# A change to a kernel

A Trainium2 kernel in raw Bass. Each change is traced through the code before it is run; then its result is given, and at the end why.

## The inputs

From the reference program:

~~~python
D_MODEL = 1024
BATCH = 1
SEQ = 512
DEPTH = 2
LRU_WIDTH = D_MODEL
LRU_BLOCKS = 8
LRU_BLOCK = LRU_WIDTH // LRU_BLOCKS
CONV_WIDTH = 4
LRU_C = 8.0
FOX_HEADS = 16
FOX_HEAD_DIM = D_MODEL // FOX_HEADS
FOX_WIDTH = FOX_HEADS * FOX_HEAD_DIM
FOX_BLOCK = 128
MLSTM_HEADS = 8
MLSTM_HEAD_DIM = D_MODEL // MLSTM_HEADS
MLSTM_WIDTH = MLSTM_HEADS * MLSTM_HEAD_DIM
MLSTM_CHUNK = 64
N_BRANCHES = 3
PEER_HEADS = 8
PEER_TOPK = 16
N_KEYS = 128
N_EXPERTS = N_KEYS * N_KEYS
PEER_QDIM = 256
PEER_HALF = PEER_QDIM // 2
PEER_BLOCK = 64
NORM_EPS = 1e-6
IN_SIZES = (LRU_WIDTH, 3 * FOX_WIDTH, FOX_HEADS, 3 * MLSTM_WIDTH, 2 * MLSTM_HEADS, MLSTM_WIDTH, N_BRANCHES * D_MODEL)
IN_COLS = LRU_WIDTH + 3 * FOX_WIDTH + FOX_HEADS + 3 * MLSTM_WIDTH + 2 * MLSTM_HEADS + MLSTM_WIDTH + N_BRANCHES * D_MODEL
kernel_name = 'hybrid_rglru_fox_mlstm_peer'
~~~

The reference program's inputs, by name, type and shape:

~~~text
x: float32 [1, 512, 1024]
norm1_w: float32 [2, 1024]
w_in: float32 [2, 1024, 11296]
lru_conv_w: float32 [2, 4, 1024]
lru_conv_b: float32 [2, 1024]
lru_wa: float32 [2, 8, 128, 128]
lru_ba: float32 [2, 1024]
lru_wx: float32 [2, 8, 128, 128]
lru_bx: float32 [2, 1024]
lru_lambda: float32 [2, 1024]
fox_fgate_b: float32 [2, 16]
mlstm_igate_b: float32 [2, 8]
mlstm_fgate_b: float32 [2, 8]
mlstm_norm_w: float32 [2, 1024]
merge_gate_b: float32 [2, 3072]
w_br_lru: float32 [2, 1024, 1024]
w_br_fox: float32 [2, 1024, 1024]
w_br_mlstm: float32 [2, 1024, 1024]
w_out: float32 [2, 1024, 1024]
norm2_w: float32 [2, 1024]
peer_wq: float32 [2, 1024, 2048]
peer_subkeys1: float32 [2, 128, 128]
peer_subkeys2: float32 [2, 128, 128]
peer_u: float32 [2, 16384, 1024]
peer_v: float32 [2, 16384, 1024]
final_norm_w: float32 [1024]
~~~

## The kernel

This version passes the check below. Parts that the changes do not touch are left out, as marked.

~~~python
from contextlib import ExitStack
from itertools import chain
import concourse.bass as bass
from concourse import mybir
import numpy as np
F32 = mybir.dt.float32
F32R = mybir.dt.float32r
I32 = mybir.dt.int32
U32 = mybir.dt.uint32
ALU = mybir.AluOpType
ACT = mybir.ActivationFunctionType
AX = mybir.AxisListType
ds = bass.ds
P = 128
SEQ = 512
# ... lines 16 to 20 left out
FOX_H, FOX_D = 16, 64
ML_H, ML_D = 8, 128
# ... lines 23 to 34 left out
NROW = ML_H + FOX_H
# ... lines 36 to 40 left out
NCHUNK = N_KEYS
# ... lines 42 to 45 left out
KEPT = 2
SPILLED = NCHUNK // 4 - KEPT
# ... lines 48 to 76 left out
class Count:
    def __init__(self, sem, plan, credit=0):
        self.sem, self.plan, self.credit, self.start = sem, plan, credit, {}
        n = 0
        for phase, (iters, per) in plan.items():
            self.start[phase] = n
            n += iters * per
        self.total = n
    def at(self, L, phase, i, n):
        return L * self.total + i * self.plan[phase][1] + (self.start[phase] + n + self.credit)
# ... lines 87 to 120 left out
def build(nc, x_in, w_stream, w_lru, pvec, nrows, fnorm, u_tab, v_tab, out):
    g_spill = nc.dram_tensor("g_spill", (NCHUNK // 4, P, 4 * ND), F32).ap()
    w_spill = nc.dram_tensor("w_spill", (NB, P, NCHUNK * WB), F32).ap()
    with ExitStack() as ctx:
        def sb(name, shape, dt=F32):
            return ctx.enter_context(nc.sbuf_tensor(name, shape, dt))
        def sem(name):
            return ctx.enter_context(nc.semaphore(name))
        bank = [ctx.enter_context(nc.psum_tensor(f"bank{b}", [P, SEQ], F32)) for b in range(2)]
# ... lines 130 to 133 left out
        vg = sb("vg", [P, 2 * KC, SEQ])
        hn_at = nc.sbuf_base
        hn = sb("hn", [P, TT, D])
        big_at = nc.sbuf_base
        big = sb("big", [P, 2 * KC, SEQ])
        att_at = nc.sbuf_base
        att = sb("att", [P, 8192])
# ... lines 141 to 143 left out
        x = sb("x", [P, TT, D])
# ... lines 145 to 150 left out
        xT = sb("xT", [P, KC, SEQ], F32R)
        junk = nc.alloc_sbuf_tensor_at("junk", [P, KC, SEQ], F32, offset=xT_at)
        w_hi = [sb(f"w_hi{b}", [P, D], F32R) for b in range(2)]
        w_lo = [sb(f"w_lo{b}", [P, D], F32R) for b in range(2)]
        ring = [sb(f"ring{s}", [P, D]) for s in range(4)]
        pv = sb("pv", [P, PV_KEPT])
        nwb = sb("nwb", [P, D])
        yT = big[:, 0:KC, :]
        merged = big[:, KC:2 * KC, :]
        bflat = big[:, :, :].rearrange("p a n -> p (a n)")
# ... lines 161 to 171 stand in the diff
        iota_i = sb("iota_i", [P, TOPK], I32)
        iota_f = sb("iota_f", [P, TOPK])
        stat = sb("stat", [P, 6, TT])
        nwc = sb("nwc", [P, 2, KC])
        hb = sb("hb", [P, 5 * KC])
        nsp = sb("nsp", [P, KC])
        hnw = sb("hnw", [P, KC])
        lp = sb("lp", [P, 3, KC])
        first_expert = sb("first_expert", [P, 1])
        iota_k = sb("iota_k", [P, N_KEYS])
        iota_ki = sb("iota_ki", [P, N_KEYS], I32)
        rows = og[0:NROW, 0:5, :]
        cum = og[0:NROW, 5, :]
        g_row = og[0:ML_H, 6, :]
        G_row = og[0:ML_H, 7, :]
# ... lines 187 to 194 stand in the diff
        f_row = floor[0:NROW, 0, :]
        i_row = floor[0:ML_H, 1, :]
        pickw = floor[:, 0, 0:P]
        lruw = att[:, 6656:6656 + 8 * P].rearrange("p (s g n) -> p s g n", s=4, g=2)
        wgate = att[:, 7680:7680 + KC * GATES]
        gt = [att[:, 6656 + j * SEQ:6656 + (j + 1) * SEQ] for j in range(2)]
        mtmp = att[:, 7680:7680 + SEQ]
# ... lines 202 to 205 left out
        TH = qk
        sc = att[:, 0:1024].rearrange("p (a n) -> p a n", a=2)
        pr = att[:, 1024:2048].rearrange("p (a n) -> p a n", a=2)
        pT = att[:, 2048:3072].rearrange("p (a n) -> p a n", a=2)
        cb = att[:, 3072:4096].rearrange("p (a n) -> p a n", a=2)
        ytok = att[:, 4096:4608].rearrange("p (t n) -> p t n", t=TT)
        nmax, rsum, rinv = (floor[:, 0, 16 * n:16 * n + 16] for n in range(3))
        E = att[:, 0:4096].rearrange("p (a s n) -> p a s n", a=2, s=4)
        gb = att[:, 4096:4608]
        gdm = att[:, 4608:5120].rearrange("p (s n) -> p s n", s=4)
        em = att[:, 5120:6144].rearrange("p (a n) -> p a n", a=2)
        hh = att[:, 6144:7168].rearrange("p (a n) -> p a n", a=2)
        sq = att[:, 7168:8192].rearrange("p (a n) -> p a n", a=2)
# ... lines 219 to 231 left out
        eqb = att[:, 1024:2048]
        tv = att[:, 2048:2176].rearrange("p (h n) -> p h n", h=PEER_H)
        pick = att[:, 2432:2816].rearrange("p (a k) -> p a k", a=3)
        e1, e2, wts = (pick[:, n, :] for n in range(3))
        wts_s = att[:, 2816:2944]
        actv = att[:, 2944:3072]
        gact = att[:, 3072:3200]
        coef = att[:, 3200:3328]
        ssum = att[:, 3328:3336]
        posu = att[:, 3336:3464].bitcast(U32)
        vflat = vg[:, :, :].rearrange("p a n -> p (a n)")
        wst_at = [vflat[:, 4096:8192], att[:, 4096:8192]]
# ... lines 244 to 246 left out
        hot = [qk[:, 2 * b:2 * b + 2, :].rearrange("p z (t n) -> p z t n", n=N_KEYS) for b in range(2)]
# ... lines 248 to 254 left out
        gin = [qk[:, :, :].rearrange("p a n -> p (a n)")[:, 0:4 * ND].rearrange("p (s n) -> p s n", s=4),
               bflat[:, 0:4 * ND].rearrange("p (s n) -> p s n", s=4)]
        cf = [att[:, n * ND:(n + 1) * ND] for n in range(2)]
# ... lines 258 to 262 left out
        def dcol(buf, at):
            return buf[:, ds(at, 1)]
        subk = pcol("sub", 0, 2 * P).rearrange("p (a n) -> p a n", a=2)
        x_loaded = sem("x_loaded")
        fnw_loaded = sem("fnw_loaded")
        consts_ready = sem("consts_ready")
        pool_step = sem("pool_step")
        params_ready = sem("params_ready")
        wgate_ready = sem("wgate_ready")
        nw_loaded = sem("nw_loaded")
        lruw_ready = sem("lruw_ready")
        w_ready = [sem(f"w_ready{s}") for s in range(4)]
        proj_done = sem("proj_done")
        g_ready = [sem(f"g_ready{q}") for q in range(NG)]
        g_stored = [sem(f"g_stored{s}") for s in range(4)]
# ... lines 278 to 286 left out
        drained_sem = [sem(f"drained{b}") for b in range(8)]
        drained = [Count(drained_sem[s], {p: (n, 1) for p, n in DRAINS.items()}, 1) for s in range(4)]
        work = [dict(N1=(1, 1), G=(1, int(b == 0)), LRU=(2, 2), COLS=(1, int(b == 3)),
                     FQ=(4, (8, 8, 16, 22)[b]), MQ=(4, (4, 4, 6, 6)[b]), N2=(1, 1), WQ=(4, 1),
# ... lines 291 to 314 left out
        y_hi_ready = Count(sem("y_hi_ready"), dict(LRU=(2, 1), FQ=(4, 2), MQ=(4, 1), MC=(4, 1)))
        y_lo_ready = Count(sem("y_lo_ready"), dict(LRU=(1, 2), FQ=(4, 1), MQ=(4, 1), MC=(4, 1)))
# ... lines 317 to 324 left out
        la_ready = Count(sem("la_ready"), dict(LRU=(2, 1)))
        ea_ready = Count(sem("ea_ready"), dict(LRU=(2, 2)))
        q_ready = Count(sem("q_ready"), dict(LRU=(2, 1)))
# ... lines 328 to 334 stand in the diff
        gdm_ready = Count(sem("gdm_ready"), dict(MQ=(4, 2)))
        dec_ready = Count(sem("dec_ready"), dict(MQ=(4, 8)))
        wts_ready = Count(sem("wts_ready"), dict(MQ=(4, 8)))
# ... lines 338 to 358 left out
        dve_step = Count(sem("dve_step"), dict(
            P=(1, 17), GE=(1, 1), LRU=(1, 32), G=(1, 22), FQ=(4, 16), MQ=(4, 6),
            WQ=(3, 82)))
# ... lines 362 to 365 left out
        def stand(eng):
            eng.sem_inc(waits_taken, 1)
# ... lines 368 to 379 left out
        def drnd(L, phase, i):
            return L * NDRAIN + i + DRAIN0[phase]
# ... lines 382 to 389 left out
        def _(sp):
# ... lines 391 to 416 left out
            def store_gelu(L, i, s):
                sp.wait_ge(drained_sem[s], drnd(L, "UE", i) + 2)
                sp.dma_start(g_spill[ds(i, 1), :, s * ND:(s + 1) * ND].rearrange("o p n -> (o p) n"), gst[s])\
                    .then_inc(g_stored[s], 16)
# ... lines 421 to 423 left out
            def load_weights(i, q):
                sp.dma_start(win[q].rearrange("p b i t -> p b (i t)"),
                             w_spill[0:NB - 1, :, ds(4 * WB * i, 4 * WB)].rearrange("b p n -> p b n")).then_inc(w_loaded[q], 16)
            with sp.Fori(0, DEPTH) as L:
# ... lines 428 to 474 left out
                for s in range(2):
                    sp.wait_ge(split_ready.sem, split_ready.at(L, "UE", ROUNDS["UE"] - 1, s + 3))
                    load_value(L, SPILLED + 1, s)
# ... lines 478 to 480 left out
                for s in range(2, 4):
                    sp.wait_ge(proj_done, slots_done(L, "VE", 1, s - 3))
                    load_value(L, SPILLED + 1, s)
                for s in range(4):
                    sp.wait_ge(g_stored[s], 16 * SPILLED * (L + 1) + 16)
                stand(sp)
# ... lines 487 to 506 left out
        def _(pool):
            nc.gpsimd.memset(ident[:, :], 0.0).then_inc(pool_step, 1)
            nc.gpsimd.memset(mask_q[:, :], 0.0).then_inc(pool_step, 1)
            nc.gpsimd.memset(mask_k[:, :], 0.0).then_inc(pool_step, 1)
            nc.gpsimd.memset(ones[:, :], 1.0).then_inc(pool_step, 1)
# ... lines 512 to 518 stand in the diff
                                    base=0, pattern=[[-1, P]], channel_multiplier=1).then_inc(consts_ready, 1)
            nc.gpsimd.affine_select(out=mask_k[:, :], in_=mask_k[:, :], compare_op=ALU.is_ge, fill=-NEG,
                                    base=0, pattern=[[1, P]], channel_multiplier=-1).then_inc(consts_ready, 1)
# ... lines 522 to 531 stand in the diff
                stand(pool)
                nc.gpsimd.indirect_dma_start(
                    out=grow[n % NG], out_offset=None, in_=table,
# ... lines 535 to 544 left out
            def split_parts(b, src, n, L, ph, i, k):
                stand(pool)
                nc.gpsimd.tensor_tensor(w_hi[b][:, 0:n], src, ones[:, 0:1].to_broadcast([P, n]), ALU.mult)\
# ... lines 548 to 557 left out
                    pool.wait_ge(proj_done, slots_done(L, ph, i, s - 1))
                    split_parts(s % 2, ring[s][:, :], D, L, ph, i, s)
            def split_rounds(L, ph):
                with pool.Fori(0, ROUNDS[ph]) as i:
                    split_round(L, ph, i)
            with pool.Fori(0, DEPTH) as L:
                pool.wait_ge(wgate_ready, 16 * L + 16)
                pool.wait_ge(proj_done, slots_done(L, "LRU", 0, 0))
                split_parts(1, wgate, KC * GATES, L, "G", 0, 0)
                split_round(L, "LRU", 0, (0,))
                pool.wait_ge(filled[4].sem, filled[4].at(L, "G", 0, 1))
                stand(pool)
# ... lines 570 to 577 stand in the diff
                forget_rows(0)
                split_rounds(L, "FV")
                split_rounds(L, "MA")
                with pool.Fori(0, 3) as i:
                    split_round(L, "FQ", i)
                    pool.wait_ge(filled[7].sem, filled[7].at(L, "FQ", i, LAST_C + 1))
                    stand(pool)
                    forget_rows(i + 1)
                split_rounds(L, "MV")
# ... lines 587 to 594 stand in the diff
                stand(pool)
                gate_rows(0)
                split_round(L, "MQ", 0, (2, 3))
                for i in range(1, 4):
                    pool.wait_ge(filled[6].sem, sums(filled, L, f"G{i - 1}1"))
                    pool.wait_ge(filled[7].sem, sums(filled, L, f"M{i - 1}1"))
                    stand(pool)
# ... lines 602 to 627 left out
        def _(pe):
            for b in range(8):
                pe.sem_inc(drained_sem[b], 1)
            pe.wait_ge(consts_ready, 5)
# ... lines 632 to 679 left out
            def project(L, ph, i, s, x, order=None):
                pe.wait_ge(split_ready.sem, split_ready.at(L, ph, i, s + 1))
                pe.wait_ge(drained_sem[s], drnd(L, ph, i) + 1)
# ... lines 683 to 685 left out
            def project_beside(L, ph, i, x, step, slots=range(4)):
                for s in slots:
                    pe.wait_ge(split_ready.sem, split_ready.at(L, ph, i, s + 1))
                    pe.wait_ge(drained_sem[s], drnd(L, ph, i) + 1)
# ... lines 690 to 698 left out
            def tokens_beside(L, ph, i, hi, lo, step):
                for s in range(4):
                    pe.wait_ge(split_ready.sem, split_ready.at(L, ph, i, s + 1))
                    n = 0
                    for t in range(TT):
                        if s == 0:
                            pe.wait_ge(drained_sem[t], drnd(L, ph, i) + 1)
# ... lines 706 to 716 left out
            def project_tokens(L, ph, i, hi, lo):
                for s in range(4):
# ... lines 719 to 721 left out
                    for t in range(TT):
                        if s == 0:
                            pe.wait_ge(drained_sem[t], drnd(L, ph, i) + 1)
# ... lines 725 to 748 left out
            with pe.Fori(0, DEPTH) as L:
# ... lines 750 to 754 left out
                def gate_products(i, slots=range(4)):
                    pe.wait_ge(lruw_ready, 32 * L + (16 * i + 16))
                    for s in slots:
                        pe.wait_ge(drained_sem[s], drnd(L, "LRU", i) + 2)
# ... lines 759 to 776 left out
                merge(L, "MA", y_hi_lru, ("LRU", 0, 2))
                pe.wait_ge(rows_ready.sem, rows_ready.at(L, "G", 0, 3))
                fill_wait(7, L, "COLS", 0, 0)
                stand(pe)
                for t in range(TT):
                    mm = nc.tensor.transpose(bank[7][:, t * ML_H:(t + 1) * ML_H], g_row[:, t * P:(t + 1) * P],
# ... lines 783 to 789 stand in the diff
                        beside = tokens_beside(L, "MV", 0, of_tile(xT), xl_of_tile, 2)
                    pe.wait_ge(sel_ready.sem, sel_ready.at(L, "FQ", i, 1))
                    n6 = n7 = 0
                    for (kind, u), dense in zip(fox_steps(), fox_beside()):
                        t, h = u % 4, u // 4
                        b = 4 + u % 2
# ... lines 796 to 802 stand in the diff
                        elif kind == "S":
                            pp, hp = h // 2, h % 2
                            if u in (0, 8):
# ... lines 806 to 814 stand in the diff
                            fill_wait(6, L, "FQ", i, n6)
                            for kb in range(t + 1):
                                mm = nc.tensor.transpose(bank[6][:, kb * P:(kb + 1) * P],
                                                         pr[:, u % 2, kb * P:(kb + 1) * P], ident[:, :])
                            mm.then_inc(filled[6].sem, 1)
                            n6 += 1
                        elif kind == "V":
                            pe.wait_ge(drained_sem[6], drained[6].at(L, "FQ", i, u + 1))
                            fill_wait(7, L, "FQ", i, n7)
                            for kb in range(t + 1):
                                mm = nc.tensor.matmul(bank[7][:, 0:FOX_D], pT[:, u % 2, kb * P:(kb + 1) * P],
                                                      v_sb[:, kb, ds(4 * FOX_D * i + FOX_D * h, FOX_D)],
# ... lines 827 to 829 left out
                        else:
                            fill_wait(7, L, "FQ", i, n7)
                            for tt in range(TT):
                                mm = nc.tensor.transpose(bank[7][:, tt * P:(tt + 1) * P], ytok[:, tt, :], ident[:, :])
# ... lines 834 to 839 left out
                merge(L, "MB", y_hi, ("FQ", 3, 1))
# ... lines 841 to 844 left out
                    pe.wait_ge(drained_sem[FILL[name]], sums(drained, L, name) - 1)
                def spread(i, p):
                    def one(name, at):
# ... lines 848 to 854 stand in the diff
                def scores_of(i, p):
                    for s in (2 * p, 2 * p + 1):
                        pe.wait_ge(drained_sem[s], drnd(L, "MQ", i) + 2)
                    for s in range(TT):
                        b = 4 + s % 2
                        fill_wait(b, L, "MQ", i, 2 * p + s // 2)
                        nc.tensor.matmul(bank[b][:, 0:SEQ - s * P], qk[:, 2 * p + 1, s * P:(s + 1) * P],
                                         qk[:, 2 * p, s * P:SEQ], start=True, stop=True)\
# ... lines 863 to 870 left out
                                pe.wait_ge(wts_ready.sem, wts_ready.at(L, "MQ", i, 4 * p + s + 1))
# ... lines 872 to 877 left out
                    pe.wait_ge(ready.sem, ready.at(L, "MQ", i, p + 1))
                    sum_wait(name)
                    nc.tensor.matmul(bank[b][:, :], inv[:, :], src[:, p, :], start=True, stop=True)\
                        .then_inc(filled[b].sem, 1)
# ... lines 882 to 888 stand in the diff
                for i in range(4):
                    if i < 3:
                        beside = project_beside(L, "MQ", i + 1, x_parts(xl_mix), 6)
# ... lines 892 to 902 left out
                    dense()
                    mean(i, 0, f"h{i}0", hh, h_ready)
# ... lines 905 to 911 stand in the diff
                    mean(i, 1, f"h{i}1", hh, h_ready)
                    dense()
# ... lines 914 to 923 left out
                def last_heads():
                    def terms(s, chunks):
                        parts = y_parts(y_hi)
                        for c in chunks:
                            for w, part in ((w_hi, 0), (w_lo, 0), (w_hi, 1)):
                                mm = nc.tensor.matmul(bank[s][:, :], w[s % 2][:, c * P:(c + 1) * P], parts(c)[part],
                                                      start=(c == 0 and w is w_hi and part == 0), stop=(c == KC - 1 and part == 1))
                        return mm
                    pe.wait_ge(y_lo_ready.sem, y_lo_ready.at(L, "MQ", 2, 1))
                    for s in range(2, 4):
                        pe.wait_ge(split_ready.sem, split_ready.at(L, "MC", 0, s + 1))
                        pe.wait_ge(drained_sem[s], drnd(L, "MC", 0) + 1)
                        terms(s, range(KC - 2))
                    pe.wait_ge(y_lo_ready.sem, y_lo_ready.at(L, "MQ", 3, 1))
                    for s in range(2, 4):
                        terms(s, (KC - 2,))
                    pe.wait_ge(y7_lo_ready.sem, y7_lo_ready.at(L, "MQ", 0, 1))
# ... lines 941 to 943 left out
                stand(pe)
# ... lines 945 to 954 left out
                with pe.Fori(0, 4) as i:
                    for s in range(4):
                        project(L, "WQ", i, s, query_parts, (0, 2, 4, 6, 1, 3, 5, 7) if s == 0 else None)
                    for s in range(4):
                        pe.wait_ge(drained_sem[s], drnd(L, "WQ", i) + 2)
# ... lines 960 to 966 left out
                def experts(i, s):
                    pe.wait_ge(hi_done.sem, hi_done.at(L, "UE", i, s + 1))
                    pe.wait_ge(drained_sem[(s + 2) % 4], drnd(L, "UE", i) + 1 + s // 2)
# ... lines 970 to 979 left out
                for s in range(2):
                    pe.wait_ge(drained_sem[s], drnd(L, "UE", 0) + 1)
# ... lines 982 to 1011 left out
                for s in range(4):
                    pe.wait_ge(drained_sem[s], drnd(L, "ACC", 0) + 1)
# ... lines 1014 to 1034 left out
                def last_values(i, s):
# ... lines 1036 to 1038 left out
                    for t in range(DENSE):
                        cols = slice(t * P, t * P + P)
                        terms = ((ch, w_hi), (cl, w_hi), (ch, w_lo))
                        for n, (cc, w) in enumerate(terms):
# ... lines 1043 to 1051 left out
                stand(pe)
# ... lines 1053 to 1056 left out
                    expert_values(last, s, False, False)
                last_values(last, 3)
        @block.scalar
# ... lines 1060 to 1065 stand in the diff
                nc.scalar.activation(junk[:, 2 * t + h, :], x[:, t, h * SEQ:(h + 1) * SEQ], ACT.Square, scale=D ** -0.5,
                                     accum_out=stat[:, 4 + h, t:t + 1]).then_inc(square_done.sem, 1)
            def square(ph, t):
# ... lines 1069 to 1071 left out
            def token_factors(L, ph, there):
# ... lines 1073 to 1076 left out
                for k, t in enumerate(TILES[ph]):
# ... lines 1078 to 1082 left out
            def values_there(L):
                def wait(t):
                    for b in ((4, 5), (6, 7), (0, 1), (2, 3))[t]:
                        act.wait_ge(drained_sem[b], drained[b].at(L, "N1", 0, 0))
                    stand(act)
                return wait
            def evac_norm(L, ph):
                act.wait_ge(nwc_loaded, 80 * L + 80)
                for c, b in enumerate(TURN_BANK[ph]):
                    act.wait_ge(xt_filled.sem, xt_filled.at(L, ph, 0, c + 1))
                    nc.scalar.activation(xT[:, c, :], bank[b][:, :], ACT.Copy, scale=nwc[:, int(ph == "N2"), c:c + 1])\
# ... lines 1094 to 1096 left out
            def values(L, ph, i):
                proj_wait(L, ph, i, 3)
                for t in range(TT):
                    nc.scalar.copy(v_sb[:, t, i * SEQ:(i + 1) * SEQ], bank[t][:, :]).then_inc(drained_sem[t], 1)
            def lru_high(L, i):
                act.wait_ge(lru_done.sem, lru_done.at(L, "LRU", i, 1))
                nc.scalar.copy(y_hi_lru[:, 4 * i:4 * i + 4, :], yT[:, 4 * i:4 * i + 4, :]).then_inc(y_hi_ready.sem, 1)
            def gate(L, ph, branch, i, j):
                proj_wait(L, ph, i, j)
                act.wait_ge(drained_sem[2 + j], drnd(L, ph, i) + 1)
                nc.scalar.activation(gt[j], bank[j][:, :], ACT.Tanh, scale=0.5,
                                     bias=dcol(hb, 2 * i + (2 * KC + branch * KC + j)))\
                    .then_inc(drained_sem[j], 1)
            def merge_gates(L, ph, branch, begun=0):
                with act.Fori(begun, 4) as i:
                    for j in range(2):
                        gate(L, ph, branch, i, j)
                    if ph == "MC":
                        act.wait_ge(merged_ready.sem, merged_ready.at(L, "MC", i, 2))
                        nc.scalar.copy(m_hi[:, ds(2 * i, 2), :], merged[:, ds(2 * i, 2), :]).then_inc(y_hi_ready.sem, 1)
            with act.Fori(0, DEPTH) as L:
                act.wait_ge(layer_done.sem, layer_done.at(L, "L", 0, 0))
# ... lines 1119 to 1132 left out
                def exponential(ph, tile):
                    act.wait_ge(zexp_in.sem, zexp_in.at(L, ph, 0, 1))
                    nc.scalar.activation(tile, tile, ACT.Exp).then_inc(zexp_out.sem, 1)
# ... lines 1136 to 1144 stand in the diff
                    nc.scalar.activation(xc[i][:, s, :], bank[s][:, :], ACT.Identity, scale=pcol("conv_w", (CONV - 1) * KC + k),
                                         bias=pcol("conv_b", k)).then_inc(tap_ready.sem, 1)
                def lru_gates(i, slots):
                    for s in slots:
                        for g in range(2):
                            b = 4 + 2 * (s % 2) + g
                            act.wait_ge(filled[b].sem, filled[b].at(L, "LRU", i, s // 2 + 1))
                            nc.scalar.activation((TI[i] if g else R)[:, s, :], bank[b][:, :], ACT.Tanh, scale=0.5,
# ... lines 1153 to 1162 left out
                def decay_root(i):
                    act.wait_ge(q_ready.sem, q_ready.at(L, "LRU", i, 1))
                    nc.scalar.activation(TH[:, :, :], TH[:, :, :], ACT.Sqrt, scale=-0.25).then_inc(sq_ready.sem, 1)
# ... lines 1166 to 1198 left out
                for i in range(4):
                    n7 = beside = 0
                    todo = []
                    for (kind, u), dense in zip(fox_steps(), fox_beside()):
# ... lines 1203 to 1206 left out
                        if kind == "C":
                            act.wait_ge(filled[7].sem, filled[7].at(L, "FQ", i, n7 + 1))
                            nc.scalar.copy(cb[:, u % 2, :], bank[7][:, :]).then_inc(drained_sem[7], 1)
                            n7 += 1
                        if kind == "T":
                            act.wait_ge(filled[6].sem, filled[6].at(L, "FQ", i, u + 1))
                            nc.scalar.copy(pT[:, u % 2, 0:n], bank[6][:, 0:n]).then_inc(drained_sem[6], 1)
                        if kind == "V":
                            act.wait_ge(filled[7].sem, filled[7].at(L, "FQ", i, n7 + 1))
                            act.wait_ge(rinv_ready.sem, rinv_ready.at(L, "FQ", i, u + 1))
# ... lines 1217 to 1220 left out
                        if kind == "Y":
                            act.wait_ge(filled[7].sem, filled[7].at(L, "FQ", i, n7 + 1))
                            nc.scalar.copy(yT[:, 2 * i + u, :], bank[7][:, :]).then_inc(drained_sem[7], 1)
                            n7 += 1
                            act.wait_ge(drained_sem[7], drained[7].at(L, "FQ", i, n7))
                            nc.scalar.copy(y_hi[:, ds(2 * i + u, 1), :], yT[:, ds(2 * i + u, 1), :])\
                                .then_inc(y_hi_ready.sem, 1)
                        if todo and (kind == "V" or (kind == "T" and u == 0) or (kind == "S" and u < 2)):
                            e = todo.pop(0)
                            ne = (e % 4 + 1) * P
                            act.wait_ge(srow_ready.sem, srow_ready.at(L, "FQ", i, e + 1))
# ... lines 1232 to 1252 left out
                def decay_row(i, p):
                    act.wait_ge(filled[6].sem, sums(filled, L, f"G{i}{p}"))
                    if p:
                        act.wait_ge(dec_ready.sem, dec_ready.at(L, "MQ", i, TT))
                    nc.scalar.copy(gb, bank[6][:, :]).then_inc(drained_sem[6], 1)
                def decays(i, p):
                    act.wait_ge(drained_sem[6], sums(drained, L, f"G{i}{p}"))
                    act.wait_ge(gdm_ready.sem, gdm_ready.at(L, "MQ", i, p + 1))
                    for k in range(TT):
                        gs = gcol[:, k, 2 * i + p:2 * i + p + 1]
                        if k < TT - 1:
                            nc.scalar.activation(E[:, p, k, P:SEQ - k * P], gb[:, (k + 1) * P:], ACT.Exp,
                                                 scale=-1.0, bias=gs)
                        nc.scalar.activation(E[:, p, k, 0:P], gdm[:, k, :], ACT.Exp, scale=-1.0, bias=gs)\
                            .then_inc(dec_ready.sem, 1)
                def floors(i, p):
# ... lines 1269 to 1271 left out
                    nc.scalar.activation(floor[:, p, :], bank[7][:, :], ACT.Exp, scale=-1.0).then_inc(drained_sem[7], 1)
                def numerator(i, p):
                    act.wait_ge(filled[6].sem, sums(filled, L, f"num{i}{p}"))
                    act.wait_ge(ml_y.sem, ml_y.at(L, "MQ", i, p) - 1)
                    nc.scalar.copy(hh[:, p, :], bank[6][:, :]).then_inc(drained_sem[6], 1)
# ... lines 1277 to 1283 left out
                    act.wait_ge(hc_ready.sem, hc_ready.at(L, "MQ", i, p + 1))
# ... lines 1285 to 1288 left out
                def high_part(i):
                    act.wait_ge(ml_y.sem, ml_y.at(L, "MQ", i, 2))
                    nc.scalar.copy(y_hi[:, 2 * i:2 * i + 2, :], yT[:, 2 * i:2 * i + 2, :]).then_inc(y_hi_ready.sem, 1)
# ... lines 1292 to 1323 left out
                act.wait_ge(ml_y.sem, ml_y.at(L, "MQ", 3, 1))
                nc.scalar.copy(y_hi[:, 6, :], yT[:, 6, :]).then_inc(y_hi_ready.sem, 1)
                act.wait_ge(ml_y.sem, ml_y.at(L, "MQ", 3, 2))
                nc.scalar.copy(y_hi[:, 7, :], yT[:, 7, :]).then_inc(y7_hi_ready.sem, 1)
                merge_gates(L, "MC", 2)
                for t in range(TT):
                    act.wait_ge(drained_sem[t], drnd(L, "OUT", 0) + 2)
                    square_half(t, 0)
                def out_there(t):
                    act.wait_ge(drained_sem[t], drnd(L, "OUT", 1) + 2)
# ... lines 1334 to 1338 left out
                with act.Fori(0, 4) as i:
                    for s in range(4):
                        proj_wait(L, "WQ", i, s)
                        nc.scalar.copy(qk[:, s, :], bank[s][:, :]).then_inc(drained_sem[s], 1)
# ... lines 1343 to 1351 left out
                def expert_high(i, s):
                    act.wait_ge(turned.sem, turned.at(L, "UE", i, s + 1))
                    act.wait_ge(proj_done, slots_done(L, "UE", i, s - 1))
                    nc.scalar.copy(w_hi[s % 2][:, :], ring[2 + s % 2][:, :]).then_inc(hi_done.sem, 1)
                def value_high(i, s, later=1):
                    act.wait_ge(w_ready[s], loaded(L, "VE", i))
                    act.wait_ge(proj_done, slots_done(L, "VE", i, s - 1))
                    nc.scalar.copy(w_hi[s % 2][:, :], value_rows[later][s]).then_inc(vhi_done.sem, 1)
                def gelu_of(i, s):
# ... lines 1361 to 1363 left out
                    else:
                        act.wait_ge(g_stored[s], 16 * (L * SPILLED + i) + 16)
# ... lines 1366 to 1374 left out
                def scale_hot(k, s):
                    b, at = s % 2, 16 * (k % 8) + 4 * s
                    act.wait_ge(ones_ready.sem, ones_ready.at(L, "UW", k, s + 1))
                    for j in range(4):
                        ins = nc.scalar.activation(hot1[b][:, j, :], hot1[b][:, j, :], ACT.Copy,
                                                   scale=pickw[:, at + j:at + j + 1])
# ... lines 1381 to 1413 left out
                def coef_high(i, s):
                    act.wait_ge(cf_ready.sem, cf_ready.at(L, "VE", i, s + 1))
                    act.wait_ge(proj_done, slots_done(L, "VE", i, s - 1))
                    nc.scalar.copy(ch[s % 2][:, :], cf[s % 2]).then_inc(ch_ready.sem, 1)
# ... lines 1418 to 1430 left out
        def _(dve):
# ... lines 1432 to 1451 left out
            def diagonal(L, k):
                t = TILES["N1"][k]
                V.tensor_scalar(scaled_id[t], ident[:, :], stat[:, 3, t:t + 1], None, ALU.mult).then_inc(diag_ready.sem, 1)
# ... lines 1455 to 1498 left out
            def merge_round(L, ph, i):
                for j in range(2):
                    dve.wait_ge(proj_done, slots_done(L, ph, i, 3 + j))
                    dve.wait_ge(drained_sem[j], drnd(L, ph, i) + 2)
# ... lines 1503 to 1506 left out
                    V.scalar_tensor_tensor(out=to, in0=gt[j], scalar=1.0, in1=bank[2 + j][:, :],
                                           op0=ALU.add, op1=ALU.mult).then_inc(drained_sem[2 + j], 1)
                    if ph != "MA":
                        dve.wait_ge(drained_sem[2 + j], drnd(L, ph, i) + 2)
                        V.tensor_tensor(dst, dst, mtmp, ALU.add).then_inc(merged_ready.sem, 1)
# ... lines 1512 to 1520 left out
            dve.wait_ge(consts_ready, 5)
            token_factors(0, lambda k: None)
            with dve.Fori(0, DEPTH) as L:
# ... lines 1524 to 1532 left out
                dve.wait_ge(zexp_out.sem, zexp_out.at(L, "P", 0, 1))
# ... lines 1534 to 1560 left out
                def decay(i):
# ... lines 1562 to 1571 left out
                    for s in range(4):
                        dve.wait_ge(drained_sem[s], drnd(L, "LRU", i) + 2)
# ... lines 1574 to 1620 left out
                def gate_sums():
# ... lines 1622 to 1630 left out
                    c.step(V.scalar_tensor_tensor(out=rows[:, 0, :], in0=rows[:, 4, :], scalar=-2.0, in1=f_row,
                                                  op0=ALU.mult, op1=ALU.add))
                    c.wait()
                    yield
                    c.step(V.tensor_tensor_scan(cum, ones[0:NROW, 0:1].to_broadcast([NROW, SEQ]), rows[:, 0, :], 0.0, ALU.mult, ALU.add))
# ... lines 1636 to 1638 left out
                    c.step(V.tensor_tensor(g_row, i_row, cum[0:ML_H, :], ALU.subtract))
# ... lines 1640 to 1642 left out
                    c.wait()
                    yield
                    c.step(V.tensor_tensor(m_row, G_row, cum[0:ML_H, :], ALU.add))
                    c.wait()
                    yield
                    split_rows = ((0, NROW, cum), (G_AT, ML_H, G_row), (M_AT, ML_H, m_row))
                    for at, n, row in split_rows:
                        c.step(V.tensor_copy(row_parts[at:at + n, 0, :], row))
                        yield
                    c.wait()
                    for at, n, row in split_rows:
                        V.tensor_tensor(row_parts[at:at + n, 1, :], row, row_parts[at:at + n, 0, :].bitcast(F32), ALU.subtract)\
# ... lines 1655 to 1659 left out
                for i, pieces in enumerate((10, 10, 5)):
                    if i == 0:
                        next(row_work)
                    merge_round(L, "MA", i)
# ... lines 1664 to 1667 left out
                merge_round(L, "MA", 3)
                with dve.Fori(0, 4) as i:
                    c = Chain(dve, dve_step, L, "FQ", i)
# ... lines 1671 to 1677 left out
                    for u in range(17):
                        if u < 16:
                            t, h = u % 4, u // 4
                            b, n = 4 + u % 2, (u % 4 + 1) * P
                            if t == 0:
                                dve.wait_ge(drained_sem[7], drained[7].at(L, "FQ", i, n7["C", h]))
                            dve.wait_ge(filled[b].sem, filled[b].at(L, "FQ", i, u // 2 + 1))
                            dve.wait_ge(prob_ready.sem, prob_ready.at(L, "FQ", i, u) - 1)
                            V.tensor_tensor(sc[:, u % 2, 0:n], bank[b][:, 0:n], cb[:, h % 2, 0:n], ALU.subtract)\
                                .then_inc(drained_sem[b], 1)
                            dve.wait_ge(drained_sem[b], drained[b].at(L, "FQ", i, u // 2 + 1))
# ... lines 1689 to 1693 left out
                        if u >= 1:
                            dve.wait_ge(prob_ready.sem, prob_ready.at(L, "FQ", i, u))
# ... lines 1696 to 1700 left out
                with dve.Fori(0, 2) as i:
                    for s in range(4):
                        dve.wait_ge(drained_sem[s], drnd(L, "MO", i) + 2)
                        V.tensor_scalar(og[:, 4 * i + s, :], og[:, 4 * i + s, :], 1.0, dcol(hnw, 4 * i + s),
                                        ALU.add, ALU.mult).then_inc(og_done.sem, 1)
# ... lines 1706 to 1716 left out
                        dve.wait_ge(filled[b].sem, filled[b].at(L, "MQ", i, 2 * p + s // 2 + 1))
                        dve.wait_ge(dec_ready.sem, dec_ready.at(L, "MQ", i, 4 * p + s + 1))
                        V.tensor_tensor(E[:, p, s, 0:n], bank[b][:, 0:n], E[:, p, s, 0:n], ALU.mult)\
                            .then_inc(drained_sem[b], 1)
                        dve.wait_ge(drained_sem[b], drained[b].at(L, "MQ", i, 2 * p + s // 2 + 1))
# ... lines 1722 to 1735 left out
                def variance(i, p):
                    dve.wait_ge(filled[7].sem, summed(filled, "q", p, i))
                    dve.wait_ge(dsq_ready.sem, dsq_ready.at(L, "MQ", i, p + 1))
                    V.tensor_tensor(em[:, p, :], bank[7][:, :], em[:, p, :], ALU.add).then_inc(drained_sem[7], 1)
# ... lines 1740 to 1743 left out
                        dve.wait_ge(dev_ready.sem, dev_ready.at(L, "MQ", i, p + 1))
# ... lines 1745 to 1775 left out
                    dve.wait_ge(y_hi_ready.sem, y_hi_ready.at(L, "MQ", 3, 1))
                    V.tensor_tensor(y_lo[:, 6, :], yT[:, 6, :], y_hi[:, 6, :].bitcast(F32), ALU.subtract)\
                        .then_inc(y_lo_ready.sem, 1)
                    dve.wait_ge(y7_hi_ready.sem, y7_hi_ready.at(L, "MQ", 0, 1))
# ... lines 1780 to 1797 left out
                for t in range(TT):
                    dve.wait_ge(drained_sem[t], drnd(L, "OUT", 0) + 2)
# ... lines 1800 to 1855 left out
                def choose(t, w):
# ... lines 1857 to 1872 left out
                    for part in range(2):
# ... lines 1874 to 1908 left out
                        if sparse:
                            c.step(V.tensor_scalar(e2[:, ks], e2[:, ks], first_expert[:, :], None, ALU.add))
                            c.wait()
                            V.scalar_tensor_tensor(out=eidx[:, ks], in0=e1[:, ks], scalar=float(N_KEYS), in1=e2[:, ks],
                                                   op0=ALU.mult, op1=ALU.add).then_inc(eidx_ready.sem, 1)
                        yield
                    w3 = w.rearrange("p (h n) -> p h n", h=PEER_H)
                    V.tensor_tensor(w3, tv, tv[:, :, 0:1].to_broadcast(small), ALU.subtract).then_inc(wsm_in.sem, 1)
# ... lines 1917 to 1946 left out
                for s in range(2, 4):
                    dve.wait_ge(drained_sem[s], drnd(L, "UE", 0) + 1)
# ... lines 1949 to 2008 left out
                def coefs(i, s):
                    q = i % 4
                    if i < KEPT:
                        dve.wait_ge(drained_sem[s], drnd(L, "UE", SPILLED + i) + 2)
                    else:
                        dve.wait_ge(g_loaded[i % 2], 16 * (L * (SPILLED // 2) + i // 2))
# ... lines 2015 to 2052 left out
                def residual(k):
# ... lines 2054 to 2058 left out
                    for h in range(2):
                        b = (4, 5, 6, 7, 0, 1)[2 * t + h]
                        xs = x[:, t, SEQ * h:SEQ * h + SEQ]
                        V.tensor_tensor(xs, bank[b][:, :], xs, ALU.add).then_inc(drained_sem[b], 1)
# ... lines 2063 to 2115 left out
    for L in range(DEPTH):
# ... lines 2117 to 2145 left out
~~~

## The check

Each version is built for the chip and then run in the instruction-level simulator with its race detector on. The run must end, and the outputs must be finite and agree with the reference within bounds. A version can fail by a data race, a semaphore race, a deadlock, NaN or inf, wrong values, a read of memory that it has not written, or a refusal by the build. The simulator fills memory that was never written with NaN and refuses most reads of bytes that still belong to an earlier tile.

## Change 1, to the kernel above

~~~diff
--- before.py
+++ after.py
@@ -161,11 +161,15 @@
         v_sb = vg[:, 0:KC, :].rearrange("p (t a) c -> p t (a c)", t=TT)
         og = vg[:, KC:2 * KC, :]
         qk = sb("qk", [P, 4, SEQ])
-        fox_qk = [att[:, 4608:4608 + 4 * SEQ].rearrange("p (a n) -> p a n", a=4), qk]
+        fox_more = sb("fox_more", [P, 2, SEQ])
+        fox_proj = [att[:, 4608:4608 + 4 * SEQ].rearrange("p (a n) -> p a n", a=4), qk]
+        fox_second = [fox_more, att[:, 6656:6656 + 2 * SEQ].rearrange("p (a n) -> p a n", a=2)]
+        fox_q = [[[fox_proj[z][:, 2 * pp, :], fox_second[z][:, pp, :]] for pp in range(2)] for z in range(2)]
+        fox_k = [[fox_proj[z][:, 2 * pp + 1, :] for pp in range(2)] for z in range(2)]
         ident = sb("ident", [P, P])
         scaled_id = [hn[:, t, D - P:D] for t in range(TT)]
         ones = sb("ones", [P, P])
-        head_hot = sb("head_hot", [64 + ML_H, ML_H])
+        q_scale = sb("q_scale", [P, 2])
         inv = sb("inv", [P, P])
         mask_q = sb("mask_q", [P, P])
         mask_k = sb("mask_k", [P, P])
@@ -187,8 +191,8 @@
         m_row = og[0:ML_H, 2, :]
         G_AT, M_AT = 32, 64
         row_parts_at = nc.sbuf_base
-        row_parts = sb("row_parts", [M_AT + ML_H, 2, SEQ], F32R)
-        sel = sb("sel", [M_AT + ML_H, 4, P], F32R)
+        row_parts = sb("row_parts", [P, 2, SEQ], F32R)
+        sel = sb("sel", [P, 4, P], F32R)
         gst_all = nc.alloc_sbuf_tensor_at("gst", [P, 4 * ND], F32, offset=row_parts_at)
         gcol = sb("gcol", [P, TT, ML_H])
         floor = sb("floor", [P, 2, SEQ])
@@ -328,7 +332,7 @@
         sq_ready = Count(sem("sq_ready"), dict(LRU=(2, 1)))
         lru_done = Count(sem("lru_done"), dict(LRU=(2, 1)), 1)
         merged_ready = Count(sem("merged_ready"), dict(MB=(4, 2), MC=(4, 2)), 1)
-        sel_ready = Count(sem("sel_ready"), dict(FQ=(4, 1), MQ=(4, 1)))
+        sel_ready = Count(sem("sel_ready"), dict(FQ=(4, 1), MQ=(4, 2)))
         srow_ready = Count(sem("srow_ready"), dict(FQ=(4, 16)))
         prob_ready = Count(sem("prob_ready"), dict(FQ=(4, 16)), 2)
         rinv_ready = Count(sem("rinv_ready"), dict(FQ=(4, 16)))
@@ -512,7 +516,9 @@
             nc.gpsimd.memset(inv[:, :], 1.0 / P).then_inc(pool_step, 1)
             nc.gpsimd.iota(iota_i[:, :], pattern=[[1, TOPK]], base=0, channel_multiplier=0).then_inc(pool_step, 1)
             nc.gpsimd.iota(iota_ki[:, :], pattern=[[1, N_KEYS]], base=0, channel_multiplier=0).then_inc(pool_step, 1)
-            pool.wait_ge(pool_step, 7)
+            nc.gpsimd.memset(q_scale[:, :], FOX_D ** -0.5).then_inc(pool_step, 1)
+            nc.gpsimd.memset(row_parts[:, :, :].bitcast(F32), 0.0).then_inc(pool_step, 1)
+            pool.wait_ge(pool_step, 9)
             nc.gpsimd.affine_select(out=ident[:, :], in_=ident[:, :], compare_op=ALU.not_equal, fill=1.0,
                                     base=0, pattern=[[-1, P]], channel_multiplier=1).then_inc(consts_ready, 1)
             nc.gpsimd.affine_select(out=mask_q[:, :], in_=mask_q[:, :], compare_op=ALU.is_ge, fill=NEG,
@@ -522,10 +528,11 @@
             nc.gpsimd.tensor_copy(iota_f[:, :], iota_i[:, :]).then_inc(consts_ready, 1)
             nc.gpsimd.tensor_copy(iota_k[:, :], iota_ki[:, :]).then_inc(consts_ready, 1)
             pool.wait_ge(consts_ready, 5)
-            nc.gpsimd.tensor_tensor(head_hot[:, :], ident[0:M_AT + ML_H, G_AT:G_AT + ML_H],
-                                    ident[0:M_AT + ML_H, M_AT:M_AT + ML_H], ALU.add).then_inc(pool_step, 1)
-            pool.wait_ge(pool_step, 8)
-            pool.wait_ge(consts_ready, 5)
+            nc.gpsimd.affine_select(out=q_scale[:, 0:1], in_=q_scale[:, 0:1], compare_op=ALU.is_ge, fill=0.0,
+                                    base=FOX_D - 1, pattern=[[0, 1]], channel_multiplier=-1).then_inc(pool_step, 1)
+            nc.gpsimd.affine_select(out=q_scale[:, 1:2], in_=q_scale[:, 1:2], compare_op=ALU.is_ge, fill=0.0,
+                                    base=-FOX_D, pattern=[[0, 1]], channel_multiplier=1).then_inc(pool_step, 1)
+            pool.wait_ge(pool_step, 11)
             def gather(L, table, n):
                 if n >= NG:
                     pool.wait_ge(g_used.sem, g_used.at(L, "U", 0, n - NG + 1))
@@ -570,8 +577,8 @@
                 split_round(L, "LRU", 0, (1, 2, 3))
                 split_round(L, "LRU", 1)
                 def forget_rows(i):
-                    nc.gpsimd.tensor_copy(sel[0:NROW, :, :], ident[0:NROW, ds(4 * i + ML_H, 4)]
-                                          .unsqueeze(2).to_broadcast([NROW, 4, P])).then_inc(sel_ready.sem, 1)
+                    nc.gpsimd.tensor_copy(sel[:, :, :], ident[:, ds(4 * i + ML_H, 4)]
+                                          .unsqueeze(2).to_broadcast([P, 4, P])).then_inc(sel_ready.sem, 1)
                 split_round(L, "FZ", 0)
                 pool.wait_ge(xt_filled.sem, xt_filled.at(L, "N1", 0, 1))
                 stand(pool)
@@ -587,8 +594,9 @@
                 split_rounds(L, "MB")
                 split_rounds(L, "MO")
                 def gate_rows(i):
-                    nc.gpsimd.tensor_copy(sel[:, 0:2, :], head_hot[:, ds(2 * i, 2)]
-                                          .unsqueeze(2).to_broadcast([M_AT + ML_H, 2, P])).then_inc(sel_ready.sem, 1)
+                    for n, at in enumerate((G_AT, M_AT)):
+                        nc.gpsimd.tensor_copy(sel[:, 2 * n:2 * n + 2, :], ident[:, at + 2 * i:at + 2 * i + 2]
+                                              .unsqueeze(2).to_broadcast([P, 2, P])).then_inc(sel_ready.sem, 1)
                 split_round(L, "MQ", 0, (0, 1))
                 pool.wait_ge(filled[7].sem, filled[7].at(L, "MQ", 0, 0))
                 pool.wait_ge(filled[6].sem, filled[6].at(L, "MQ", 0, 0))
@@ -783,7 +791,6 @@
                                              ident[0:ML_H, 0:ML_H])
                 mm.then_inc(filled[7].sem, 1)
                 for i in range(4):
-                    fq = fox_qk[i % 2]
                     if i < 3:
                         beside = project_beside(L, "FQ", i, x_parts(xl_mix), 2)
                     else:
@@ -796,7 +803,7 @@
                         if kind == "C":
                             fill_wait(7, L, "FQ", i, n7)
                             for part in range(2):
-                                mm = nc.tensor.matmul(bank[7][:, :], sel[0:NROW, u, :], row_parts[0:NROW, part, :],
+                                mm = nc.tensor.matmul(bank[7][:, :], sel[:, u, :], row_parts[:, part, :],
                                                       start=(part == 0), stop=(part == 1))
                             mm.then_inc(filled[7].sem, 1)
                             n7 += 1
@@ -806,9 +813,8 @@
                                 for s in (2 * pp, 2 * pp + 1):
                                     pe.wait_ge(drained_sem[s], drnd(L, *fox_round(i)) + 2)
                             fill_wait(b, L, "FQ", i, u // 2)
-                            rowsel = slice(FOX_D * hp, FOX_D * hp + FOX_D)
-                            nc.tensor.matmul(bank[b][:, 0:(t + 1) * P], fq[rowsel, 2 * pp, t * P:(t + 1) * P],
-                                             fq[rowsel, 2 * pp + 1, 0:(t + 1) * P], start=True, stop=True)\
+                            nc.tensor.matmul(bank[b][:, 0:(t + 1) * P], fox_q[i % 2][pp][hp][:, t * P:(t + 1) * P],
+                                             fox_k[i % 2][pp][:, 0:(t + 1) * P], start=True, stop=True)\
                                 .then_inc(filled[b].sem, 1)
                         elif kind == "T":
                             pe.wait_ge(prob_ready.sem, prob_ready.at(L, "FQ", i, u + 1))
@@ -848,7 +854,7 @@
                         b = FILL[name]
                         sum_wait(name)
                         for part in range(2):
-                            mm = nc.tensor.matmul(bank[b][:, :], sel[at:at + ML_H, p, :], row_parts[at:at + ML_H, part, :],
+                            mm = nc.tensor.matmul(bank[b][:, :], sel[:, 2 * (at == M_AT) + p, :], row_parts[:, part, :],
                                                   start=(part == 0), stop=(part == 1))
                         mm.then_inc(filled[b].sem, 1)
                     return (lambda: one(f"G{i}{p}", G_AT)), (lambda: one(f"M{i}{p}", M_AT))
@@ -882,7 +888,7 @@
                 for s in range(4):
                     project(L, "MQ", 0, s, x_parts(xl_mix))
                     if s == 1:
-                        pe.wait_ge(sel_ready.sem, sel_ready.at(L, "MQ", 0, 1))
+                        pe.wait_ge(sel_ready.sem, sel_ready.at(L, "MQ", 0, 2))
                     if s in (1, 2):
                         for one in spread(0, s - 1):
                             one()
@@ -905,7 +911,7 @@
                     num_den(i, 1)
                     dense()
                     if i < 3:
-                        pe.wait_ge(sel_ready.sem, sel_ready.at(L, "MQ", i + 1, 1))
+                        pe.wait_ge(sel_ready.sem, sel_ready.at(L, "MQ", i + 1, 2))
                         spread(i + 1, 0)[0]()
                     dense()
                     mean(i, 0, f"q{i}0", sq, hsq_ready)
@@ -1060,6 +1066,7 @@
         def _(act):
             act.sem_inc(prob_ready.sem, 2)
             act.wait_ge(x_loaded, 16)
+            act.wait_ge(pool_step, 11)
             for stored in g_stored + w_stored:
                 act.sem_inc(stored, 16)
             def square_half(t, h):
@@ -1136,9 +1143,14 @@
                 exponential("P", lp[:, 0, :])
                 def fox_query_key(i, s):
                     proj_wait(L, *fox_round(i), s)
-                    nc.scalar.activation(fox_qk[i % 2][:, s, :], bank[s][:, :], ACT.Copy,
-                                         scale=FOX_D ** -0.5 if s % 2 == 0 else 1.0)\
-                        .then_inc(drained_sem[s], 1)
+                    if s % 2:
+                        nc.scalar.copy(fox_k[i % 2][s // 2], bank[s][:, :]).then_inc(drained_sem[s], 1)
+                    else:
+                        if i == 1:
+                            act.wait_ge(drained_sem[2 + s // 2], drnd(L, "MA", 3) + 2)
+                        nc.scalar.activation(fox_q[i % 2][s // 2][0], bank[s][:, :], ACT.Copy, scale=q_scale[:, 0:1])
+                        nc.scalar.activation(fox_q[i % 2][s // 2][1], bank[s][:, :], ACT.Copy, scale=q_scale[:, 1:2])\
+                            .then_inc(drained_sem[s], 1)
                 def last_tap(i, s):
                     k = 4 * i + s
                     proj_wait(L, "LRU", i, s)
~~~

### Trace

1. The diff, hunk by hunk.
- 161: `fox_qk` becomes `fox_proj`, `fox_second`, `fox_q`, `fox_k`; new SBUF `fox_more` [128,2,512]; `fox_second[1]` is `att[6656:7680]`; `head_hot` goes, `q_scale` [128,2] comes.
- 187: `row_parts` and `sel` (both F32R) go from 72 to 128 partitions; `gst_all` still starts at `row_parts_at`.
- 328: `sel_ready` MQ counts 2 per round.
- 512: two memsets on Pool (`q_scale`, `row_parts` through an F32 bitcast); `pool_step` wait 7 → 9.
- 522: the `head_hot` sum and its two waits go; two `affine_select` on `q_scale`; wait for 11.
- 570: `forget_rows` writes 128 partitions of `sel`.
- 587: `gate_rows` issues two copies into `sel[:,0:2]` and `sel[:,2:4]`.
- 783, 796, 806: `fq` goes; the "C" and "S" matmuls contract over 128 partitions.
- 848: `spread` contracts over 128 partitions, `sel` column by `at`.
- 882, 905: PE waits for 2 on `sel_ready`.
- 1060: ACT waits `pool_step` ≥ 11.
- 1136: `fox_query_key` writes two masked query copies; new wait on `drained_sem[2 + s//2]` for i = 1.

2. Space. `fox_more` adds 2·512·4 = 4096 B per partition, `q_scale` 8 B, `head_hot` frees 32 B. `row_parts` (4096 B) and `sel` (2048 B) keep their row size, since fewer partitions reserve the same bytes, so the overlay of `gst_all` is unchanged. Several sizes are left out, so no total can be formed.

3. `pool_step`. Four memsets, `inv`, two iotas and the two new memsets make 9, matching the first wait. The two selects make 11; Pool and ACT both wait for 11. The removed `wait_ge(consts_ready, 5)` repeated the one just above it, which stays. Could 11 be met by other increments? Pool stops at its own wait for 11 before issuing anything further, so only these eleven count.

4. `q_scale` values. Column 0: 63 − p ≥ 0 keeps 0.125 on partitions 0..63 and fills 0 above. Column 1: p − 64 ≥ 0 keeps 64..127. The two selects touch different columns and follow the memset by the wait for 9. ACT reads `q_scale` as a [128,1] scale after its wait for 11. The masked query times the full key block gives the 64-row product of head `hp`, plus zeros times finite keys.

5. `sel_ready`. The total per layer is 4 + 8 = 12. `at(0,"MQ",0,2)` = 6; `at(0,"MQ",1,2)` = 8; `at(0,"MQ",3,2)` = 12; `at(1,"FQ",0,1)` = 13. Each `gate_rows(i+1)` follows waits on `filled[6]` and `filled[7]` for `G{i}1`, `M{i}1`, so the value cannot pass 6 + 2i until PE has read round i. Both increments of the round are needed; nothing ambiguous remains.

6. `sel` contents. i = 0: columns 0,1 select rows 32,33 and columns 2,3 rows 64,65; i = 3: rows 38,39 and 70,71. `spread` takes column p for G and 2 + p for M, which matches. Does the new write to columns 2:4 overtake the FQ "C" reads? `gate_rows(0)` follows `filled[7].at(L,"MQ",0,0)`, the count of all FQ fills of bank 7, and those reads increment it. `forget_rows` reads `ident[:, 8+4i : 12+4i]`, at most column 23.

7. `fox_second[1]` overlays `lruw` (6656..7680) and `gt[0]`, `gt[1]`. i = 1, s = 0 writes 6656..7168 = `gt[0]` after `drained_sem[2]` ≥ `drnd(L,"MA",3)+2`; s = 2 writes `gt[1]` after `drained_sem[3]`. In `merge_round` the `scalar_tensor_tensor` reading `gt[j]` increments `drained_sem[2 + j]`, and the printed convention is +1 before and +2 after a round's drain. That closes the overwrite. i = 3 has no such wait, its previous readers being the "S" matmuls of round 1, which complete in program order ahead of the projections behind `proj_wait`. The MB gates rewrite `gt` after `proj_wait` on later PE work.

8. Two ACT reads of `bank[s]`, only the second incrementing `drained_sem[s]`. PE's wait for `drnd+2` covers the second copy by semaphore; the first precedes it in ScalarE's strict FIFO queue, writes other bytes and is the same size. The Trainium skill does not say outright that ACT completes in order, so a race report on `fox_q[..][0]` is a small possibility only.

9. `row_parts` in layer 0. DVE writes partitions 0..23, 32..39 and 64..71. The matmuls now also read 24..31, 40..63, 72..127, whose only writer is the memset, done once before the `Fori`. It reaches PE through `sel_ready`, incremented by Pool after its wait for 9. DVE's writes depend on projections fed by Pool's `split_parts`, also later than that wait. Layer 0 reads zeros there.

10. Is the F32R operand legal? Those rows are written by `memset(row_parts[:, :, :].bitcast(F32), 0.0)`, an F32 write, and consumed as an F32R matmul operand. Every printed writer of an F32R tile (`w_hi`, `xT`, `row_parts`, `y_hi`) writes it in its own dtype; bitcasts to F32 appear on reads. The Trainium skill does not say whether the build accepts such a producer, so this stays open as a possible refusal, not a finding.

11. `row_parts` in layer 1. `gst_all` is [128, 4·ND] F32 at `row_parts_at`, on all 128 partitions. In phase UE of layer 0 the gelu tiles `gst[s]` are filled and `store_gelu` sends them to `g_spill`. The definition of `gst` and the gelu write are left out; the printed store shows whole-partition tiles written under the name `gst`. Those bytes begin at `row_parts` byte 0, so they cover at least the start of its 4096 B.

12. Who rewrites them before layer 1's first "C" matmul? `forget_rows(0)` rewrites all 128 partitions and 4 columns of `sel` under its own name. For `row_parts`, the `split_rows` loop rewrites only the 40 rows of step 9. The memset is outside the layer loop and does not run again. So `row_parts[:, 0, :]` at L = 1, i = 0, u = 0 reads 88 partitions last written as `gst`. The old slices `0:NROW` and `at:at+ML_H` kept the reads on rewritten rows; the new full-height reads lose that.

13. What follows? Numerically, `sel` is zero on those rows and gelu values are finite, so the sums would hold. The check, however, refuses most reads of bytes that still belong to another tile, and these bytes were last written through `gst`, not `row_parts`. This is met on every schedule once layer 1 reaches FQ. Ordering against the `g_spill` stores is carried by the layer boundary, with SP's waits on `g_stored` printed.

14. Weighing. Counts, masks and the `gt` overlay close in steps 3 to 7. A build refusal from the 4 KiB growth or the F32 memset of an F32R operand would come first, but no printed line establishes either. The race of step 8 is possible only. The stale read of steps 11 to 13 follows from printed lines on every schedule, provided the simulator tracks ownership across the `alloc_sbuf_tensor_at` overlay; if it does not, the version would pass. The forecast is a refused read of `row_parts` rows still holding `gst` data in layer 1's first "C" matmul.

Verdict before the run: it reads memory that it has not written, or goes out of bounds (chance of passing: 36 in 100).

### Result

The version read memory that it had not written, or went out of bounds.

~~~text
RuntimeError: Attempt to read data for sbuf tensor row_parts (id: 50) accessed memory that's potentially conflicting with
  - gst_58 (line 196, 
~~~

## Trying a fix

Steps 11 to 13 found it: tensor row_parts (id: 50) is read where gst_58 last wrote; the message is cut after "line 196,". Each layer must rewrite the padding rows, after the gst stores and before DVE fills its 40 rows, hence beside forget_rows(0).

~~~diff
--- before.py
+++ after.py
@@ -582,4 +582,7 @@
                 split_round(L, "FZ", 0)
                 pool.wait_ge(xt_filled.sem, xt_filled.at(L, "N1", 0, 1))
+                stand(pool)
+                nc.gpsimd.memset(row_parts[:, :, :].bitcast(F32), 0.0).then_inc(pool_step, 1)
+                pool.wait_ge(pool_step, L + 12)
                 stand(pool)
                 forget_rows(0)
~~~

The memset gives all 128 partitions back to row_parts in each layer. Its wait for L + 12 precedes the FV and MA splits; DVE's row copies follow merge_round(L, "MA", 0), which needs those splits. Increments 12 and 13 come after both waits for 11. No space is added. The memset's order after the last gst store likely matches that of forget_rows(0), which writes sel there. That left-out chain and the two-copy drain of step 8 are the remaining risks. Chance of passing: 77 in 100.

The patched version passed the check.

The pass confirms that rewriting the padding rows per layer is enough, and that neither step 8's two copies nor the added counts draw a report; it was not run on a chip. The patch cures the fault and leaves the first `row_parts` memset redundant. That the row copies follow `merge_round(L, "MA", 0)` rests partly on left-out lines. Narrower `row_parts` reads would also do, giving up the full-height contraction.

## Why change 1 failed

The rule is the check's: for most reads, this matmul's among them, bytes read through one tensor may not still belong to another tensor placed over them. `gst_all` takes its place from `offset=row_parts_at`. Before the change the slices `0:NROW` and `at:at + ML_H` kept each read on rows that `split_rows` rewrites in every layer.

On a chip `sel` is zero on those partitions, so finite gelu values would likely add nothing (not run); likely only the checker objects.

The trace in hindsight. Steps 11 to 13 decided it, by the right cause.

The result settles that the build accepted the 4096 B growth (step 2) and the F32 memset of an F32R operand (step 10), and that ownership is tracked across the overlay (step 14). The patched version keeps step 8's two copies without a report.

Step 11 rested on left-out lines for `gst` and `ND`. Step 7 inferred the `drnd` convention and the MB ordering. Step 13's ordering through the layer boundary rested on SP's printed waits and, for the other engines, on left-out lines; the patched version relies on that ordering too, and passed.

To carry over. When a change widens a read to bytes that only a one-time fill writes, check whether another tensor placed over any of those bytes writes them inside the loop before the next trip's read.
